# A change to a kernel

A Trainium2 kernel in raw Bass. Each change is traced through the code before it is run; then its result is given, and at the end why.

## The inputs

From the reference program:

~~~python
D_MODEL = 2048
BATCH = 1
SEQ = 256
DEPTH = 1
CHUNK = 64
EPS = 1e-6
M_HEADS = 8
M_HEAD_DIM = D_MODEL // M_HEADS
M_WIDTH = M_HEADS * M_HEAD_DIM
M_CONV = 4
A_HEADS = 8
A_QK_DIM = D_MODEL // (2 * A_HEADS * 2) * 2
A_V_DIM = 2 * A_QK_DIM
A_QK_WIDTH = A_HEADS * 2 * A_QK_DIM
A_WIDTH = A_HEADS * A_V_DIM
Q_BLOCK = 128
ALIBI_SLOPES = 2.0 ** (-8.0 * np.arange(1, A_HEADS + 1) / A_HEADS)
D_FF = 5632
FF_CONV = 3
IN_SIZES = (2 * M_WIDTH,
            M_WIDTH,
            M_WIDTH,
            2 * M_HEADS,
            A_QK_WIDTH,
            A_QK_WIDTH,
            A_WIDTH,
            2 * D_MODEL)
IN_TOTAL = int(sum(IN_SIZES))
IN_SPLITS = [int(s) for s in np.cumsum(IN_SIZES)[:-1]]
kernel_name = 'hybrid_mlstm_diffattn_convffn'
_drawn_inputs = setup_inputs
def setup_inputs(seed: int = 0) -> dict:
    key = jax.random.key(seed)
    ks = jax.random.split(key, 24)
    f32 = jnp.float32
    def nrm(k, shape, scale):
        return jax.random.normal(k, shape, f32) * scale
    def gain(k, n):
        return 1.0 + nrm(k, (DEPTH, n), 0.02)
    b_i = nrm(ks[3], (DEPTH, M_HEADS), 0.1)
    b_f = jnp.linspace(3.0, 6.0, M_HEADS, dtype=f32)[None, :] + nrm(ks[4], (DEPTH, M_HEADS), 0.1)
    return {
        'x': nrm(ks[0], (BATCH, SEQ, D_MODEL), 1.0),
        'g_pre_mix': gain(ks[1], D_MODEL),
        'w_in': nrm(ks[2], (DEPTH, D_MODEL, IN_TOTAL), D_MODEL ** -0.5),
        'b_gates': jnp.concatenate([b_i, b_f], axis=-1),
        'm_conv_w': nrm(ks[5], (DEPTH, M_CONV, 2 * M_WIDTH), M_CONV ** -0.5),
        'm_conv_b': nrm(ks[6], (DEPTH, 2 * M_WIDTH), 0.02),
        'm_head_norm': gain(ks[7], M_WIDTH),
        'lambda_q1': nrm(ks[8], (DEPTH, A_QK_DIM), 0.1),
        'lambda_k1': nrm(ks[9], (DEPTH, A_QK_DIM), 0.1),
        'lambda_q2': nrm(ks[10], (DEPTH, A_QK_DIM), 0.1),
        'lambda_k2': nrm(ks[11], (DEPTH, A_QK_DIM), 0.1),
        'a_head_norm': gain(ks[12], A_WIDTH),
        'w_branch_m': nrm(ks[13], (DEPTH, M_WIDTH, D_MODEL), M_WIDTH ** -0.5),
        'w_branch_a': nrm(ks[14], (DEPTH, A_WIDTH, D_MODEL), A_WIDTH ** -0.5),
        'w_out': nrm(ks[15], (DEPTH, D_MODEL, D_MODEL), D_MODEL ** -0.5),
        'g_post_mix': gain(ks[16], D_MODEL),
        'g_pre_ffn': gain(ks[17], D_MODEL),
        'w_up': nrm(ks[18], (DEPTH, D_MODEL, 2 * D_FF), D_MODEL ** -0.5),
        'ffn_conv_w': nrm(ks[19], (DEPTH, FF_CONV, 2 * D_FF), FF_CONV ** -0.5),
        'ffn_conv_b': nrm(ks[20], (DEPTH, 2 * D_FF), 0.02),
        'w_down': nrm(ks[21], (DEPTH, D_FF, D_MODEL), D_FF ** -0.5),
        'g_post_ffn': gain(ks[22], D_MODEL),
    }
def setup_inputs(seed=0):
    import zlib
    import numpy as np
    out = dict(_drawn_inputs(seed))
    spreads = {}
    factors = {'m_conv_b': 8.0,
     'm_head_norm': 6.09,
     'a_head_norm': 4.23,
     'g_post_mix': 3.504,
     'g_pre_ffn': 3.415,
     'ffn_conv_b': 3.428,
     'g_post_ffn': 4.887}
    for name, (base, spread) in spreads.items():
        noise = np.random.default_rng([zlib.crc32(name.encode()), seed]).standard_normal(out[name].shape)
        drawn = base * np.exp(spread * noise) if base else spread * noise
        out[name] = __import__('jax').numpy.asarray(drawn.astype(out[name].dtype))
    for name, factor in factors.items():
        out[name] = (out[name] * factor).astype(out[name].dtype)
    return out
~~~

## The kernel

This version passes the check below. Parts that the changes do not touch are left out, as marked.

~~~python
from contextlib import ExitStack
import numpy as np
import concourse.bass as bass
from concourse import mybir
F32 = mybir.dt.float32
F32R = mybir.dt.float32r
ALU = mybir.AluOpType
ACT = mybir.ActivationFunctionType
AX_X = mybir.AxisListType.X
ds = bass.ds
P = 128
T = 256
TB = T // P
D = 2048
KT = D // P
HEADS = 8
HD = D // HEADS
QKD = 128
DFF = 5632
# ... lines 20 to 29 left out
RING = 4
UNIT = 1024
PITCH = UNIT + 32
LOOKAHEAD = 3
UNITS_CHUNK = KT // 2
TURNS_MIX, U_MIX = 4, 8 * UNITS_CHUNK
TURNS_BR, U_BR = 4, 3 * UNITS_CHUNK
TURNS_OUT, U_OUT = KT // 4, 8
TURNS_UP, U_UP = DFF // 512, 2 * UNITS_CHUNK
TURNS_DOWN, U_DOWN = FT // 4, 8
BASE_MIX = 0
BASE_BR = BASE_MIX + TURNS_MIX * U_MIX
BASE_OUT = BASE_BR + TURNS_BR * U_BR
BASE_UP = BASE_OUT + TURNS_OUT * U_OUT
BASE_DOWN = BASE_UP + TURNS_UP * U_UP
UNITS = BASE_DOWN + TURNS_DOWN * U_DOWN
def away(u):
    return u % RING * PITCH
# ... lines 48 to 51 left out
def home_mix(u):
    return level_h(u) if u % U_MIX // UNITS_CHUNK in (2, 5) else away(u)
C_GPM, C_GMH, C_GAH, C_GPF = 0, 16, 32, 48
C_GB = 64
# ... lines 56 to 62 stand in the diff
PIECES = ((0, 0, HALF), (0, HALF, HALF), (1, 0, HALF), (1, HALF, HALF // 2), (1, HALF + HALF // 2, HALF // 2))
PIECES_EARLY = (0, 1, 3)
ROW_PIECES = ((0, 0, HALF), (0, HALF, HALF)) + tuple((1, c, HALF // 2) for c in range(0, D, HALF // 2))
QUARTER = D // 4
PIECES_OF = [[i for i, p in enumerate(PIECES) if p[0] == b] for b in range(TB)]
ROW_PIECES_OF = [[i for i, p in enumerate(ROW_PIECES) if p[0] == b] for b in range(TB)]
S_ID, S_ALIBI, S_TRI, S_SLOPE, S_ALL = 0, 128, 512, 640, 648
# ... lines 70 to 81 left out
def channel_rows(a):
# ... lines 83 to 85 left out
    rows = [a[n].reshape(-1, P) for n in ("g_pre_mix", "m_head_norm", "a_head_norm", "g_pre_ffn")]
# ... lines 87 to 89 left out
def build_layer(nc, x, w_in, w_branch_m, w_branch_a, w_out, g_post_mix, w_up, w_down, g_post_ffn,
# ... lines 91 to 97 left out
    with ctx:
        def sb(name, shape, dt=F32, stack=ctx):
            return stack.enter_context(nc.sbuf_tensor(name, shape, dt))
        def sem(name):
            return ctx.enter_context(nc.semaphore(name))
        raw = sb("raw", [P, RING, UNIT])
        w_hi = sb("w_hi", [P, RING * PITCH], F32R)
        w_lo = sb("w_lo", [P, RING * PITCH], F32R)
        sb("h_shift", [P, 16])
        h = sb("h", [P, 2 * KT * T + 16], F32R)
        h_hi, h_lo = (h[:, i * KT * T:(i + 1) * KT * T].rearrange("p (k t) -> p k t", t=T) for i in range(2))
        chan = sb("chan", [P, C_ALL])
        shp = sb("shp", [P, S_ALL])
        stat = sb("stat", [P, 16])
        terms = sb("terms", [P, 3, 4])
        ident = shp[:, S_ID:S_ID + P]
        mix = ExitStack()
        gm = sb("gm", [P, KT, T], stack=mix)
        hm_hi = sb("hm_hi", [P, KT, T], F32R, stack=mix)
# ... lines 117 to 145 left out
        x1 = sb("x1", [P, TB, D])
# ... lines 147 to 149 left out
        xn = sb("xn", [P, TB, D])
        gate = xn[:, 0, :].rearrange("p (t c) -> p t c", c=T)
        poly = xn[:, 1, :].rearrange("p (t c) -> p t c", c=T)
        ps = ctx.enter_context(nc.psum_tensor("ps", [P, 8, 512], F32))
        raw_loaded = [sem(f"raw_loaded{i}") for i in range(RING)]
        raw_free = sem("raw_free")
        hi_done = sem("hi_done")
        lo_done = raw_free
        pe_done = sem("pe_done")
        x_loaded = [sem(f"x_loaded{i}") for i in range(len(ROW_PIECES))]
# ... lines 160 to 165 left out
        x_ms = sem("x_ms")
        x_sum = sem("x_sum")
        x_rs = sem("x_rs")
# ... lines 169 to 174 stand in the diff
        gates_psum = sem("gates_psum")
        gates_lo = sem("gates_lo")
        gates_sb = sem("gates_sb")
# ... lines 178 to 227 left out
        gained = sem("gained")
# ... lines 229 to 237 left out
        val_read = sem("val_read")
        act_ready = sem("act_ready")
        fin_ready = sem("fin_ready")
# ... lines 241 to 247 stand in the diff
        gate_log, fT = gate_g[:, 768:1024], gate_g[:, 1024:1280]
        f_lo = neg_g[:].rearrange("p h t -> p (h t)")[F_ROW:F_ROW + HEADS, 1280:1536]
# ... lines 250 to 255 stand in the diff
            b, c0, n = PIECES[i]
            return tensor[:, b, c0:c0 + n]
        def row_piece(tensor, i):
            b, c0, n = ROW_PIECES[i]
            return tensor[:, b, c0:c0 + n]
        def ps_piece(i):
            b, c0, n = PIECES[i]
            return ps[:, 4 * b + c0 // 512:4 * b + (c0 + n) // 512, :].rearrange("p b c -> p (b c)")
        def rows_place(u, by_halves):
            return (u % 4, u // 4) if by_halves else (u // 2, u % 2)
        def last_split(u):
            if u < RING:
                return w_hi[:, level_ks(u):level_ks(u) + UNIT], w_lo[:, level_ks(u):level_ks(u) + UNIT]
            return h_units[0][:, u % RING, :], h_units[1][:, u % RING, :]
        def next_tile(u, first, last):
            if first:
                return {5: 4, 6: 5, 7: 6}.get(u)
            if last:
# ... lines 274 to 278 left out
        def _(sp):
            def load(n, slot, dst_src):
                sp.wait_ge(raw_free, n + 1)
                dst, src = dst_src
                sp.dma_start(dst, src).then_inc(raw_loaded[slot], 16)
# ... lines 284 to 302 left out
            for i in range(len(ROW_PIECES)):
                sp.dma_start(row_piece(gm_rows, i), row_piece(x_v, i)).then_inc(x_loaded[i], 16)
            sp.dma_start(v[:, 0, 0, 0:KT * 2 * HEADS], chan_rows[:, C_ALL:C_ALL + KT * 2 * HEADS]).then_inc(wif_loaded, 16)
# ... lines 306 to 321 left out
            for i in range(len(ROW_PIECES)):
                sp.wait_ge(fin_ready, i + 1)
                sp.dma_start(row_piece(out_v, i), row_piece(xn, i)).then_inc(stored, 16)
            sp.wait_ge(stored, 16 * len(ROW_PIECES))
        @block.gpsimd
        def _(pool):
# ... lines 328 to 332 left out
            def root(out_ap, in_ap, eps):
                n = out_ap.shape[1]
                nc.gpsimd.tensor_tensor(out_ap, in_ap, terms[:, eps, 0:n], ALU.add)
                pool.drain()
# ... lines 337 to 341 left out
            nc.gpsimd.memset(hm_hi[:, :, 0:P].bitcast(F32), 0.0).then_inc(wif_zero, 1)
# ... lines 343 to 347 left out
            def inverse_root(b, column, ready, count, out_column, done):
                pool.wait_ge(ready, count)
                nc.gpsimd.tensor_tensor(stat[:, out_column + b:out_column + b + 1], stat[:, column:column + 1],
                                        terms[:, 0, 0:1], ALU.pow).then_inc(done, 1)
# ... lines 352 to 356 left out
            src, dst = a0, a1
            for k in (1, 2, 4, 8, 16, 32, 64, 128):
                then(nc.gpsimd.tensor_tensor(dst[:, PADS:], src[:, PADS:], src[:, PADS - k:384 - k], ALU.add))
                src, dst = dst, src
# ... lines 361 to 363 left out
            src, dst = g0, g1
            for k in (1, 2, 4, 8, 16, 32, 64, 128):
# ... lines 366 to 368 left out
                src, dst = dst, src
# ... lines 370 to 382 left out
            with pool.Fori(0, TURNS_MIX) as g:
# ... lines 384 to 389 left out
                pool.drain()
                nc.gpsimd.tensor_tensor(ss[:, 8:12], ss[:, 8:12], den, ALU.add)
                pool.drain()
                root(ss[:, 12:16], ss[:, 8:12], 2).then_inc(m_rs, 1)
            for b in range(TB):
                inverse_root(b, S_MS + PIECES_OF[b][0], mix_sum, b + 1, S_RS, mix_rs)
                inverse_root(b, X_MS + ROW_PIECES_OF[b][0], x_sum, TB + b + 1, X_RS, x_rs)
            for b in range(TB):
                inverse_root(b, S_MS + PIECES_OF[b][0], mix_sum, TB + b + 1, S_RS, mix_rs)
        @block.scalar
        def _(scalar):
            def copy(out_ap, in_ap, scale=1.0):
                return nc.scalar.activation(out_ap, in_ap, ACT.Copy, scale=scale)
            def split(n4, n, slot, at):
                scalar.wait_ge(raw_loaded[slot], n4 * 16 + 16)
                scalar.wait_ge(pe_done, n + 1)
                copy(w_hi[:, at:at + UNIT], raw[:, slot, :]).then_inc(hi_done, 1)
            def split_ahead(turn, per_turn, base, u, home):
                u += LOOKAHEAD
# ... lines 409 to 424 stand in the diff
                                     accum_out=stat[:, column + i:column + i + 1]).then_inc(done, 1)
            nc.scalar.sem_inc(read_act, 2)
            nc.scalar.sem_inc(ga_read, 1)
            scalar.dma_start(shp[:, 0:S_ALIBI], consts[:, 0:S_ALIBI]).then_inc(ident_loaded, 16)
            scalar.dma_start(chan[:, 0:C_EARLY], chan_rows[:, 0:C_EARLY]).then_inc(chan_loaded, 16)
            for i in range(len(ROW_PIECES)):
                scalar.wait_ge(x_loaded[i], 16)
                squares(row_piece(gm_rows, i), i, ROW_PIECES[i], ha_hi[:].rearrange("p t c -> p (t c)"), X_MS, x_ms)
            scalar.wait_ge(wif_loaded, 16)
            scalar.wait_ge(wif_zero, 1)
# ... lines 435 to 443 stand in the diff
            scalar.dma_start(lams[:, 0:4 * QKD], lambdas.partition_broadcast(P)).then_inc(lam_loaded, 16)
            def gate_rows():
                scalar.wait_ge(gates_psum, 1)
                for part, row in ((iT, LO_ROW), (f_lo, LO_ROW + F_ROW)):
                    ins = nc.scalar.activation(part, ps[row:row + HEADS, 7, 0:T], ACT.Identity,
                                               bias=chan[row:row + HEADS, C_GB:C_GB + 1])
                ins.then_inc(gates_lo, 1)
            def gate_exponents():
                scalar.wait_ge(gates_sb, 1)
                nc.scalar.activation(gate_log, fT, ACT.Abs)
                scalar.drain()
# ... lines 455 to 457 left out
                scalar.drain()
# ... lines 459 to 461 left out
            def conv_terms(g, c, pair, dst, tiles):
                for t in tiles:
                    tile = g * 4 + (t + (KT if c == 4 else 0))
                    nc_in = ps[:, 2 * pair + t // 2, t % 2 * T:t % 2 * T + T]
                    ins = nc.scalar.activation(dst[:, t, :], nc_in, ACT.Identity, bias=chan[:, ds(tile + C_MCB, 1)],
                                               scale=chan[:, ds(tile + (C_MCW + 96), 1)])
# ... lines 468 to 477 stand in the diff
                        copy(qT[:], banks(0, 2, T)).then_inc(read_act, 1)
                    if u == 15:
                        scalar.wait_ge(pe_done, g * U_MIX + units_done(u))
                        copy(kT[:], banks(2, 2, T)).then_inc(read_act, 1)
                    if u == 23:
                        scalar.wait_ge(pe_done, g * U_MIX + units_done(u))
                        copy(v[:, :, :, 0:HD], ps[:, 0:2, :].rearrange("p b (j c) -> p b j c", j=2)).then_inc(read_act, 1)
# ... lines 485 to 493 left out
                    if u == 25:
                        scalar.wait_ge(a_probT, g + 1)
                        copy(attnT[:], ps[:, 4:6, 0:384]).then_inc(a_probT_sb, 1)
# ... lines 497 to 510 left out
                    if u in (31, 32, 39, 40):
# ... lines 512 to 514 left out
                        if t0 == 0:
                            scalar.wait_ge(pe_done, g * U_MIX + units_done(u))
# ... lines 517 to 529 left out
                    if u == 47:
                        scalar.wait_ge(pe_done, g * U_MIX + units_done(u))
                        copy(v[:, :, :, 0:HD], ps[:, 2:4, :].rearrange("p b (j c) -> p b j c", j=2)).then_inc(read_act, 1)
# ... lines 533 to 541 left out
                    if u == 55:
                        scalar.wait_ge(pe_done, g * U_MIX + units_done(u))
# ... lines 544 to 551 left out
                    if u == 63:
                        scalar.wait_ge(pe_done, g * U_MIX + units_done(u))
# ... lines 554 to 557 left out
            with scalar.Fori(0, TURNS_BR) as g:
                for u in range(U_BR):
                    split_ahead(g, U_BR, BASE_BR, u, away)
                    if u == 7:
                        scalar.wait_ge(pe_done, g * U_BR + units_done(BASE_BR + u))
                        scalar.wait_ge(y_ready, g + 1)
                        nc.scalar.activation(ga[:], banks(4, 2, T), ACT.Tanh, scale=0.5).then_inc(ga_read, 1)
            def split_last(first_unit, u):
                n = first_unit + u
                scalar.wait_ge(raw_loaded[u % RING], n // RING * 16 + 16)
                if u < RING:
                    scalar.wait_ge(pe_done, n + 1)
                copy(last_split(u)[0], raw[:, u % RING, :]).then_inc(hi_done, 1)
            def rows_phase(turns, per_turn, base, src, scale, src_ready, then_load, rest=None):
                for k in range(RING):
                    copy(ks_hi[:, k:k + 1, :], src[:, k:k + 1, :], scale=scale).then_inc(ks_h, 1)
                if rest:
                    rest()
                def turn(g, first, last):
                    for u in range(per_turn):
# ... lines 578 to 585 left out
                        if k:
                            copy(ks_hi[:, k % RING:k % RING + 1, :], src[:, ds(g * 4 + k, 1), :], scale=scale).then_inc(ks_h, 1)
# ... lines 588 to 591 left out
            def load_residual():
                scalar.dma_start(x1[:], x_v).then_inc(xres_loaded, 16)
# ... lines 594 to 597 left out
            def output_squares(i, phase):
                if i in PIECES_EARLY:
                    scalar.wait_ge(piece_done, phase * len(PIECES_EARLY) + PIECES_EARLY.index(i) + 1)
                else:
                    last = (BASE_UP, UNITS)[phase] - 1
                    scalar.wait_ge(pe_done, units_done(last if i == len(PIECES) - 1 else last - RING))
                squares(ps_piece(i), i, PIECES[i], act_flat, S_MS, ms_piece)
            def residual_squares(i):
                scalar.wait_ge(x1_ready, i + 1)
                squares(row_piece(x1, i), i, ROW_PIECES[i], act_flat[:, TB * D:], X_MS, x_ms)
            def first_up_split(u):
                scalar.wait_ge(raw_loaded[u], BASE_UP // RING * 16 + 16)
                copy(w_hi[:, away(u):away(u) + UNIT], raw[:, u, :]).then_inc(hi_done, 1)
# ... lines 611 to 615 left out
            first_up_split(0)
            first_up_split(1)
            output_squares(3, 0)
            output_squares(4, 0)
# ... lines 620 to 626 stand in the diff
                    ins = nc.scalar.activation(dst[:, t, :], ps[:, 2 * pair + t // 2, t % 2 * T:t % 2 * T + T], ACT.Identity,
                                               bias=chan[:, ds(tile + C_FCB, 1)], scale=chan[:, ds(tile + (C_FCW + 176), 1)])
                    if t % 2:
                        ins.then_inc(up_bias, 1)
            def value_terms(g):
                scalar.wait_ge(pe_done, g * U_UP + units_done(BASE_UP + U_UP - 1))
                up_terms(g, FT, 1, gate[:, 4:8, :])
            def up_turn(g, first):
                for u in range(U_UP):
                    if u or not first:
                        split_ahead(g, U_UP, BASE_UP, u, away)
                    if u == 0 and not first:
                        value_terms(g - 1)
                    if u == 7:
                        scalar.wait_ge(pe_done, g * U_UP + units_done(BASE_UP + u))
# ... lines 642 to 660 left out
        def _(vec):
            def stt(out_ap, in0, scalar, in1, op0, op1):
                return nc.vector.scalar_tensor_tensor(out=out_ap, in0=in0, scalar=scalar, in1=in1, op0=op0, op1=op1)
            def split(n, slot, at):
                vec.wait_ge(hi_done, n + 1)
                nc.vector.tensor_tensor(w_lo[:, at:at + UNIT], raw[:, slot, :],
                                        w_hi[:, at:at + UNIT].bitcast(F32), ALU.subtract).then_inc(lo_done, 1)
            def split_ahead(turn, per_turn, base, u, home):
                u += LOOKAHEAD
                split(turn * per_turn + (base + u), u % RING, home(u))
            def norm_tiles(count, gain, between):
# ... lines 672 to 693 stand in the diff
                    nc.vector.tensor_scalar(quarter_of(dst, b, q), quarter_of(src, b, q), stat[:, X_RS + b:X_RS + b + 1], None,
                                            ALU.mult).then_inc(xn_ready, 1)
            mean_square(ROW_PIECES_OF[0], X_MS, x_ms, 0, x_sum)
            normed(0, gm_rows, gm_rows, 0)
            mean_square(ROW_PIECES_OF[1], X_MS, x_ms, 0, x_sum)
            vec.wait_ge(wif_h, 1)
            for col, c0 in ((0, 0), (F_ROW, HEADS)):
# ... lines 701 to 711 stand in the diff
                nc.vector.tensor_tensor(fT, ps[F_ROW:F_ROW + HEADS, 7, 0:T], f_lo, ALU.add).then_inc(gates_sb, 1)
            lams = on[:].rearrange("p a b c -> p (a b c)")
            def lambda_dots():
                nc.vector.tensor_scalar(chan[:, C_GMH:C_GMH + KT], chan[:, C_GMH:C_GMH + KT], 0.5, None, ALU.mult)
                nc.vector.tensor_scalar(chan[:, C_GAH:C_GAH + KT], chan[:, C_GAH:C_GAH + KT], 1.0 - LAM_INIT, None,
# ... lines 717 to 719 left out
                vec.drain()
                nc.vector.reduce_sum(lam[:, 0:2], lams[:, 512:768].rearrange("p (a c) -> p a c", a=2), AX_X).then_inc(lam_dots, 1)
            def lambda_full():
                vec.wait_ge(lam_exp, 1)
                stt(lam[:, 2:3], lam[:, 1:2], -LAM_INIT, lam[:, 0:1], ALU.add, ALU.subtract)
# ... lines 725 to 729 left out
            def conv_taps(g, c, pair, dst, tiles, taps, first_tile, weight, stride):
                for j in range(1, taps):
                    for t in tiles:
                        tile = g * 4 + (first_tile + t)
                        off = t % 2 * T
                        ins = stt(dst[:, t, j:], ps[:, 2 * pair + t // 2, off:off + T - j],
                                  chan[:, ds(tile + (weight + (taps - 1 - j) * stride), 1)], dst[:, t, j:], ALU.mult, ALU.add)
                    if j < taps - 1:
                        vec.drain()
# ... lines 739 to 750 stand in the diff
                        vec.wait_ge(a_score, g * 2 + (j + 1))
                        stt(prob[:, 2 * j:2 * j + 2, :], alibi, shp[:, ds(g * 2 + (S_SLOPE + j), 1)],
                            ps[:, 4 + 2 * j:6 + 2 * j, 0:384], ALU.mult, ALU.add)
                        vec.drain()
                        nc.vector.reduce_max(mx[:, j, 0, :], prob[:, 2 * j:2 * j + 2, 0:128], AX_X)
                        nc.vector.reduce_max(mx[:, j, 1, :], prob[:, 2 * j:2 * j + 2, 128:384], AX_X)
                        vec.drain()
                        nc.vector.tensor_scalar(mx[:, j, :, :], mx[:, j, :, :], -SCALE_A, None, ALU.mult).then_inc(a_max, 1)
                    if u in (21, 23):
# ... lines 760 to 762 left out
                        vec.drain()
# ... lines 764 to 766 left out
                        vec.drain()
# ... lines 768 to 785 left out
                    if u in (31, 33, 39, 41):
# ... lines 787 to 791 left out
                        if t0 == 2:
                            vec.drain().then_inc(read_dve, 1)
                    if u in (35, 44):
                        dst = (qT if u == 35 else kT)[:].rearrange("p t c -> p (t c)")
                        vec.wait_ge(conv_tanh, g * 2 + (1 if u == 35 else 2))
                        stt(dst, flat[:, 0:4 * T], 1.0, dst, ALU.add, ALU.mult).then_inc(qk_ready, 1)
                    if u == 44:
                        vec.drain()
# ... lines 800 to 823 left out
                    if u == 59:
                        vec.wait_ge(m_onT, g + 1)
                        vec.wait_ge(read_act, g * 6 + 7)
                        stt(flat[:, 0:4 * T].rearrange("p (a b) -> p a b", a=2), og[:].rearrange("p (a t) c -> p a (t c)", a=2),
                            1.0, ps[:, 4:6, :], ALU.add, ALU.mult).then_inc(m_gated, 1)
# ... lines 829 to 840 left out
            def branch_sum(g):
                vec.wait_ge(pe_done, g * U_BR + units_done(BASE_BR + U_BR - 1))
                vec.wait_ge(ga_read, g + 2)
                stt(halves(y_tmp[:]), halves(ga[:]), 1.0, ps[:, 2:4, :], ALU.add, ALU.mult).then_inc(ba_read, 1)
                vec.drain()
                nc.vector.tensor_tensor(y[:, ds(g * 4, 4), :], y[:, ds(g * 4, 4), :], y_tmp[:], ALU.add).then_inc(y_ready, 1)
            def branch_turn(g, last):
                for u in range(U_BR):
                    split_ahead(g, U_BR, BASE_BR, u, away)
                    if u == 15:
                        vec.wait_ge(pe_done, g * U_BR + units_done(BASE_BR + u))
                        vec.wait_ge(read_act, 6 * TURNS_MIX + 2)
                        stt(halves(y[:, ds(g * 4, 4), :]), halves(gm[:, ds(g * 4, 4), :]), 1.0, ps[:, 0:2, :],
                            ALU.add, ALU.mult).then_inc(bm_read, 1)
# ... lines 855 to 859 left out
            def split_last(first_unit, u):
                vec.wait_ge(hi_done, first_unit + u + 1)
                hi, lo = last_split(u)
                nc.vector.tensor_tensor(lo, raw[:, u % RING, :], hi.bitcast(F32), ALU.subtract).then_inc(lo_done, 1)
            def rows_phase(turns, per_turn, base, src, scale, tiles_before, rest, late_rest=None):
                def lo(k, slot, count):
                    vec.wait_ge(ks_h, count)
                    stt(ks_lo[:, slot:slot + 1, :], src[:, k, :], scale, ks_hi[:, slot:slot + 1, :].bitcast(F32),
                        ALU.mult, ALU.subtract).then_inc(ks_done, 1)
# ... lines 869 to 887 left out
            def gain_piece(i, phase):
                b, c0, n = PIECES[i]
                vec.wait_ge(ms_piece, phase * len(PIECES) + i + 1)
                nc.vector.tensor_tensor(piece(xn, i), ps_piece(i), gpost[:, 0, c0:c0 + n], ALU.mult).then_inc(gained, 1)
            def residual(b, phase, dst, done):
                vec.drain()
                vec.wait_ge(mix_rs, TB * phase + b + 1)
                for i in ROW_PIECES_OF[b]:
                    stt(row_piece(dst, i), row_piece(xn, i), stat[:, S_RS + b:S_RS + b + 1], row_piece(x1, i),
                        ALU.mult, ALU.add).then_inc(done, 1)
# ... lines 898 to 901 left out
            mean_square(PIECES_OF[0], S_MS, ms_piece, 0, mix_sum)
            residual(0, 0, x1, x1_ready)
            mean_square(ROW_PIECES_OF[0], X_MS, x_ms, len(ROW_PIECES), x_sum)
            gain_piece(2, 0)
            split(BASE_UP, 0, away(0))
            gain_piece(3, 0)
            normed(0, xn, x1, TB, range(2))
# ... lines 909 to 918 stand in the diff
            def value_tail(g):
                vec.wait_ge(up_bias, g * 4 + 4)
                conv_taps(g, 1, 1, gate[:, 4:8, :], (2, 3), 3, FT, C_FCW, 88).then_inc(val_read, 1)
                vec.drain()
                stt(act[:, ds(g * 4, 4), :], gate[:, 0:4, :], 0.5, gate[:, 4:8, :], ALU.mult, ALU.mult).then_inc(act_ready, 1)
            def up_turn(g, first):
                for u in range(U_UP):
                    if u or not first:
                        split_ahead(g, U_UP, BASE_UP, u, away)
                    if u == 0 and not first:
                        value_head(g - 1)
                    if u == 2 and not first:
# ... lines 931 to 935 left out
                    if u == 11:
                        vec.wait_ge(gate_sq, g + 1)
                        nc.vector.tensor_scalar(poly[:, 0:4, :], poly[:, 0:4, :], 0.044715, 1.0, ALU.mult, ALU.add)
                        vec.drain()
# ... lines 940 to 946 left out
            rows_phase(TURNS_DOWN, U_DOWN, BASE_DOWN, act, 1.0, KT, lambda: value_head(TURNS_UP - 1),
                       lambda: value_tail(TURNS_UP - 1))
            vec.wait_ge(gpost_loaded, 32)
            for b in range(TB):
                for i in PIECES_OF[b][:-1]:
                    gain_piece(i, 1)
                mean_square(PIECES_OF[b], S_MS, ms_piece, len(PIECES), mix_sum)
                gain_piece(PIECES_OF[b][-1], 1)
                residual(b, 1, xn, fin_ready)
        @block.tensor
        def _(pe):
            def three(out_ap, stat_hi, stat_lo, mov_hi, mov_lo, start, stop):
                nc.tensor.matmul(out_ap, stat_hi, mov_hi, start=start, stop=False, skip_group_check=True)
                nc.tensor.matmul(out_ap, stat_hi, mov_lo, start=False, stop=False, skip_group_check=True)
# ... lines 961 to 975 stand in the diff
                    c = level_h(u) + kk * 512
                    for b in range(TB):
                        last = three(ps[:, 2 * pair + b, :], h_hi[:, k, b * P:(b + 1) * P], h_lo[:, k, b * P:(b + 1) * P],
# ... lines 979 to 1009 stand in the diff
                        out_ap = place(b)
                        last = nc.tensor.matmul(out_ap, weights[:, part * P:(part + 1) * P],
                                                v[:, s, j, 0:out_ap.shape[1]], start=i == 0, stop=i == len(parts) - 1)
                return last
            def heads_out():
                for t in range(4):
                    for b in range(TB):
                        last = nc.tensor.transpose(ps[:, 4 + t // 2, t % 2 * T + b * P:t % 2 * T + (b + 1) * P],
                                                   on[:, b, t // 2, t % 2 * P:(t % 2 + 1) * P], ident)
# ... lines 1019 to 1037 stand in the diff
                    if u % UNITS_CHUNK == 0:
                        if c in (5, 6):
# ... lines 1040 to 1051 stand in the diff
                        pe.wait_ge(gates_sb, 1)
                        for j in range(2):
                            for m in range(2):
                                q, k = qT[:, 2 * j + m, :], kT[:, 2 * j + m, :]
                                bank = 4 + 2 * j + m
                                nc.tensor.matmul(ps[:, bank, 0:P], q[:, 0:P], k[:, 0:P], start=True, stop=True)
                                last = nc.tensor.matmul(ps[:, bank, P:P + T], q[:, P:T], k[:, 0:T], start=True, stop=True)
                            last.then_inc(a_score, 1)
                    if u == 24:
                        pe.wait_ge(a_prob, g * 2 + 2)
                        for j in range(2):
                            for b in range(3):
                                last = nc.tensor.transpose(ps[:, 4 + j, b * P:(b + 1) * P], prob[:, 2 * j, b * P:(b + 1) * P], ident)
                        last.then_inc(a_probT, 1)
                    if u == 27:
                        pe.wait_ge(a_probT_sb, g + 1)
                        pe.wait_ge(read_act, g * 6 + 5)
                        for j in range(2):
                            last = head_values(attnT[:, j, :], j, lambda b: ps[:, 6 + j, b * HD:(b + 1) * HD])
                        last.then_inc(a_num, 1)
# ... lines 1072 to 1074 left out
                    if u == 46:
                        pe.wait_ge(qk_ready, g * 2 + 2)
                        pe.wait_ge(a_done, g + 1)
                        for j in range(2):
                            for s in range(2):
                                for dt in range(2):
                                    last = nc.tensor.matmul(ps[:, 4 + j, (0, 256)[s]:(256, 384)[s]],
                                                            kT[:, 2 * j + dt, s * P:(s + 1) * P], qT[:, 2 * j + dt, s * P:T],
                                                            start=dt == 0, stop=dt == 1)
                        last.then_inc(m_score, 1)
                    if u == 51:
                        pe.wait_ge(m_at, g + 1)
                        pe.wait_ge(read_act, g * 6 + 6)
                        for j in range(2):
                            last = head_values(prob[:, 2 + j, :], j, lambda b: ps[:, 4 + 2 * j + b, 0:HD + 1])
                        last.then_inc(m_num, 1)
# ... lines 1091 to 1109 left out
            def rows_unit(u, b, first, last, banks=range(2)):
                kslot, half = rows_place(u, first or last)
                at = away(u) if first and u < LOOKAHEAD else level_ks(u)
                hi, lo = last_split(u) if last else (w_hi[:, at:at + UNIT], w_lo[:, at:at + UNIT])
# ... lines 1114 to 1124 left out
            def rows_phase(turns, per_turn, base, tiles_before, bank_waits):
                def waits(g, u, first, last=False):
# ... lines 1127 to 1129 left out
                    if half == 0:
                        pe.wait_ge(ks_done, g * 4 + (tiles_before + k + 1))
                    ready(g * per_turn + (base + u))
                def turn(g, first):
                    for u in range(per_turn):
                        waits(g, u, first)
                        for b in range(TB):
                            ins = rows_unit(u, b, first, False)
                        ins.then_inc(pe_done, 1)
# ... lines 1139 to 1141 left out
                for i, (b, c0, n) in enumerate(PIECES):
                    banks = range(c0 % HALF // 512, (c0 % HALF + n) // 512)
                    for u in range(c0 // HALF * RING, (c0 // HALF + 1) * RING):
# ... lines 1145 to 1147 left out
                        if i not in PIECES_EARLY:
                            ins.then_inc(pe_done, 1)
                    if i in PIECES_EARLY:
                        ins.then_inc(piece_done, 1)
            def out_banks(half):
                if half == 0:
                    pe.wait_ge(ga_read, TURNS_BR + 1)
                    pe.wait_ge(bm_read, TURNS_BR + 1)
                    pe.wait_ge(m_on, TURNS_MIX)
# ... lines 1157 to 1177 stand in the diff
                up_turn(g, False)
            def down_banks(half):
                pe.wait_ge(*((gate_read, 2 * TURNS_UP + 1) if half == 0 else (val_read, TURNS_UP + 1)))
            rows_phase(TURNS_DOWN, U_DOWN, BASE_DOWN, KT, down_banks)
# ... lines 1182 to 1199 left out
~~~

## The check

Each version is built for the chip and then run in the instruction-level simulator with its race detector on. The run must end, and the outputs must be finite and agree with the reference within bounds. A version can fail by a data race, a semaphore race, a deadlock, NaN or inf, wrong values, a read of memory that it has not written, or a refusal by the build. The simulator fills memory that was never written with NaN and refuses most reads of bytes that still belong to an earlier tile.

## Change 1, to the kernel above

~~~diff
--- before.py
+++ after.py
@@ -56,7 +56,7 @@
 C_MCW, C_MCB = 65, 193
 C_FCW, C_FCB = 225, 489
 C_ALL = 577
-C_EARLY = 65
+C_EARLY = 128
 F_ROW, LO_ROW = 32, 64
 X_MS, X_RS, S_MS, S_RS = 0, 6, 8, 13
 HALF = D // 2
@@ -169,6 +169,8 @@
         xn_ready = sem("xn_ready")
         h_psum = sem("h_psum")
         h_hi_done = sem("h_hi_done")
+        first_hi = sem("first_hi")
+        first_lo = sem("first_lo")
         h_done = sem("h_done")
         wif_h = sem("wif_h")
         wif_ready = sem("wif_ready")
@@ -241,7 +243,7 @@
         stored = sem("stored")
         block = ctx.enter_context(nc.Block())
         def tile_bank(k):
-            return (2, 3, 4, 5, 6, 2, 3, 4)[k // 2]
+            return 7 if k == 0 else (2, 3, 4, 5, 6, 2, 3, 4)[k // 2]
         gate_a = og[:].rearrange("p t c -> p (t c)")[0:HEADS, :]
         gate_g = neg_g[:].rearrange("p h t -> p (h t)")[0:HEADS, :]
         iT = gate_a[:, 768:1024]
@@ -250,6 +252,12 @@
         wif_raw = v[:, 0, 0, 0:KT * 2 * HEADS].rearrange("p (k c) -> p k c", c=2 * HEADS)
         gm_rows = gm[:].rearrange("p (b k) t -> p b (k t)", b=TB)
         h_units = [h[:, 16 + i * KT * T:16 + (i + 1) * KT * T].rearrange("p (s c) -> p s c", c=UNIT) for i in range(2)]
+        def ends_group(k):
+            return k == 0 or k % 2 == 1
+        def begins_group(k):
+            return k == 1 or k % 2 == 0
+        def groups_with(count, k):
+            return count // KT * 9 + (k + 1 if k < 2 else k // 2 + 2)
         def quarter_of(tensor, b, q):
             return tensor[:, b, q * QUARTER:(q + 1) * QUARTER]
         def piece(tensor, i):
@@ -409,16 +417,21 @@
                 split(turn * (per_turn // RING) + (base + u) // RING, turn * per_turn + (base + u), u % RING, home(u))
             def banks(lo, n, k):
                 return ps[:, lo:lo + n, :].rearrange("p b (t c) -> p (b t) c", c=k)
-            def norm_tiles(count, gain, between=None, at=0):
+            def norm_tiles(count, gain, between):
                 for k in range(KT):
-                    if k == at and between:
-                        between()
-                    if k % 2 == 0:
-                        scalar.wait_ge(h_psum, (count + k) // 2 + 1)
+                    if k in between:
+                        between[k]()
+                    if begins_group(k):
+                        scalar.wait_ge(h_psum, groups_with(count, k))
                     ins = copy(h_hi[:, k, :], ps[:, tile_bank(k), k % 2 * T:k % 2 * T + T],
                                scale=chan[:, gain + k:gain + k + 1])
-                    if k % 2:
+                    if ends_group(k):
                         ins.then_inc(h_hi_done, 1)
+            def split_first():
+                scalar.wait_ge(raw_loaded[0], 16)
+                scalar.wait_ge(pe_done, 1)
+                copy(w_hi[:, away(0):away(0) + 512], raw[:, 0, 0:512]).then_inc(first_hi, 1)
+                copy(w_hi[:, away(0) + 512:away(0) + UNIT], raw[:, 0, 512:UNIT]).then_inc(hi_done, 1)
             def squares(src, i, place, scratch, column, done):
                 b, c0, n = place
                 nc.scalar.activation(scratch[:, b * D + c0:b * D + c0 + n], src, ACT.Square, scale=float(D) ** -0.5,
@@ -435,9 +448,8 @@
             copy(hm_hi[:, :, 0:HEADS], wif_raw[:, :, 0:HEADS])
             copy(hm_hi[:, :, F_ROW:F_ROW + HEADS], wif_raw[:, :, HEADS:]).then_inc(wif_h, 1)
             scalar.wait_ge(chan_loaded, 16)
-            norm_tiles(0, C_GPM, lambda: split(0, 0, 0, away(0)), 6)
-            split(0, 1, 1, away(1))
-            split(0, 2, 2, away(2))
+            norm_tiles(0, C_GPM, {2: split_first, 4: lambda: split(0, 1, 1, away(1)), 6: lambda: split(0, 2, 2, away(2)),
+                                  12: lambda: split(0, 3, 3, away(3))})
             scalar.dma_start(chan[:, C_EARLY:C_ALL], chan_rows[:, C_EARLY:C_ALL]).then_inc(chan_loaded, 16)
             scalar.dma_start(shp[:, S_ALIBI:S_ALL], consts[:, S_ALIBI:S_ALL]).then_inc(tables_loaded, 16)
             lams = on[:].rearrange("p a b c -> p (a b c)")
@@ -468,10 +480,11 @@
                 ins.then_inc(conv_bias, 1)
             def mix_turn(g, first):
                 for u in range(U_MIX):
-                    split_ahead(g, U_MIX, BASE_MIX, u, home_mix)
-                    if first and u == 1:
+                    if u or not first:
+                        split_ahead(g, U_MIX, BASE_MIX, u, home_mix)
+                    if first and u == 8:
                         gate_rows()
-                    if first and u == 4:
+                    if first and u == 11:
                         gate_exponents()
                     if u == 7:
                         scalar.wait_ge(pe_done, g * U_MIX + units_done(u))
@@ -620,7 +633,7 @@
             first_up_split(2)
             for i in ROW_PIECES_OF[1]:
                 residual_squares(i)
-            norm_tiles(KT, C_GPF, lambda: first_up_split(3), 10)
+            norm_tiles(KT, C_GPF, {10: lambda: first_up_split(3)})
             def up_terms(g, first_tile, pair, dst):
                 for t in range(4):
                     tile = g * 4 + (first_tile + t)
@@ -672,22 +685,27 @@
                 for k in range(KT):
                     if k in between:
                         between[k]()
-                    if k % 2 == 0:
-                        vec.wait_ge(h_hi_done, (count + k) // 2 + 1)
+                    if begins_group(k):
+                        vec.wait_ge(h_hi_done, groups_with(count, k))
                     stt(h_lo[:, k, :], ps[:, tile_bank(k), k % 2 * T:k % 2 * T + T], chan[:, gain + k:gain + k + 1],
                         h_hi[:, k, :].bitcast(F32), ALU.mult, ALU.subtract).then_inc(h_done, 1)
             nc.vector.sem_inc(raw_free, RING)
             for starts_at_one in (m_gated, y_ready, bm_read, ba_read, gate_read, val_read, act_ready):
                 nc.vector.sem_inc(starts_at_one, 1)
-            def mean_square(pieces, column, ready, before, done):
+            def partial_sum(pieces, column, ready, before, j):
                 first = stat[:, column + pieces[0]:column + pieces[0] + 1]
-                for i in pieces[1:-1]:
-                    vec.wait_ge(ready, before + i + 1)
-                    nc.vector.tensor_scalar(first, first, stat[:, column + i:column + i + 1], None, ALU.add)
-                    vec.drain()
+                vec.wait_ge(ready, before + pieces[j] + 1)
+                nc.vector.tensor_scalar(first, first, stat[:, column + pieces[j]:column + pieces[j] + 1], None, ALU.add)
+                vec.drain()
+            def full_sum(pieces, column, ready, before, done):
+                first = stat[:, column + pieces[0]:column + pieces[0] + 1]
                 i = pieces[-1]
                 vec.wait_ge(ready, before + i + 1)
                 nc.vector.tensor_scalar(first, first, stat[:, column + i:column + i + 1], EPS, ALU.add, ALU.add).then_inc(done, 1)
+            def mean_square(pieces, column, ready, before, done):
+                for j in range(1, len(pieces) - 1):
+                    partial_sum(pieces, column, ready, before, j)
+                full_sum(pieces, column, ready, before, done)
             def normed(b, dst, src, count, quarters=range(4)):
                 vec.wait_ge(x_rs, count + b + 1)
                 for q in quarters:
@@ -701,11 +719,17 @@
                 ins = nc.vector.tensor_tensor(hm_hi[:, :, LO_ROW + col:LO_ROW + col + HEADS], wif_raw[:, :, c0:c0 + HEADS],
                                               hm_hi[:, :, col:col + HEADS].bitcast(F32), ALU.subtract)
             ins.then_inc(wif_ready, 1)
-            normed(1, gm_rows, gm_rows, 0)
+            normed(1, gm_rows, gm_rows, 0, range(2))
             vec.wait_ge(chan_loaded, 16)
-            norm_tiles(0, C_GPM, {6: lambda: split(0, 0, away(0))})
-            split(1, 1, away(1))
-            split(2, 2, away(2))
+            def split_first():
+                normed(1, gm_rows, gm_rows, 0, range(2, 4))
+                for c, hi, lo, n in ((0, first_hi, first_lo, 1), (512, hi_done, lo_done, 1)):
+                    at = away(0) + c
+                    vec.wait_ge(hi, n)
+                    nc.vector.tensor_tensor(w_lo[:, at:at + 512], raw[:, 0, c:c + 512], w_hi[:, at:at + 512].bitcast(F32),
+                                            ALU.subtract).then_inc(lo, 1)
+            norm_tiles(0, C_GPM, {2: split_first, 4: lambda: split(1, 1, away(1)), 6: lambda: split(2, 2, away(2)),
+                                  12: lambda: split(3, 3, away(3))})
             def gate_sums():
                 vec.wait_ge(gates_lo, 1)
                 nc.vector.tensor_tensor(iT, ps[0:HEADS, 7, 0:T], iT, ALU.add)
@@ -739,12 +763,12 @@
                 return ins
             def mix_turn(g, first):
                 for u in range(U_MIX):
-                    split_ahead(g, U_MIX, BASE_MIX, u, home_mix)
-                    if first and u == 2:
+                    if u or not first:
+                        split_ahead(g, U_MIX, BASE_MIX, u, home_mix)
+                    if first and u == 9:
                         gate_sums()
-                    if first and u == 3:
                         lambda_dots()
-                    if first and u == 6:
+                    if first and u == 13:
                         lambda_full()
                     if u in (18, 20):
                         j = (u - 18) // 2
@@ -909,10 +933,18 @@
             mean_square(PIECES_OF[1], S_MS, ms_piece, 0, mix_sum)
             gain_piece(4, 0)
             residual(1, 0, x1, x1_ready)
-            normed(0, xn, x1, TB, range(2, 4))
-            mean_square(ROW_PIECES_OF[1], X_MS, x_ms, len(ROW_PIECES), x_sum)
-            normed(1, xn, x1, TB)
-            norm_tiles(KT, C_GPF, {at: (lambda u=u: split(BASE_UP + u, u, away(u))) for u, at in ((1, 4), (2, 6), (3, 10))})
+            residual_sums = ROW_PIECES_OF[1], X_MS, x_ms, len(ROW_PIECES)
+            normed(0, xn, x1, TB, range(2, 3))
+            partial_sum(*residual_sums, 1)
+            normed(0, xn, x1, TB, range(3, 4))
+            partial_sum(*residual_sums, 2)
+            full_sum(*residual_sums, x_sum)
+            normed(1, xn, x1, TB, range(2))
+            def second_split():
+                split(BASE_UP + 1, 1, away(1))
+                normed(1, xn, x1, TB, range(3, 4))
+            norm_tiles(KT, C_GPF, {2: lambda: normed(1, xn, x1, TB, range(2, 3)), 4: second_split,
+                                   6: lambda: split(BASE_UP + 2, 2, away(2)), 8: lambda: split(BASE_UP + 3, 3, away(3))})
             def value_head(g):
                 vec.wait_ge(up_bias, g * 4 + 3)
                 conv_taps(g, 1, 1, gate[:, 4:8, :], (0, 1), 3, FT, C_FCW, 88)
@@ -961,15 +993,16 @@
                 return nc.tensor.matmul(out_ap, stat_lo, mov_hi, start=False, stop=stop, skip_group_check=True)
             def ready(n):
                 pe.wait_ge(lo_done, n + 1 + RING)
-            def unit_channels(u, pair, a_hi_t, a_lo_t):
-                for kk in range(2):
+            def unit_channels(u, pair, a_hi_t, a_lo_t, rows=range(2)):
+                for kk in rows:
                     k = 2 * (u % UNITS_CHUNK) + kk
                     for t in range(4):
                         c = away(u) + kk * 512 + t * P
                         last = three(ps[:, 2 * pair + t // 2, t % 2 * T:t % 2 * T + T],
                                      w_hi[:, c:c + P], w_lo[:, c:c + P], a_hi_t[:, k, :], a_lo_t[:, k, :],
                                      start=k == 0 and t % 2 == 0, stop=k == KT - 1)
-                last.then_inc(pe_done, 1)
+                if 1 in rows:
+                    last.then_inc(pe_done, 1)
             def unit_tokens(u, pair):
                 for kk in range(2):
                     k = 2 * (u % UNITS_CHUNK) + kk
@@ -979,31 +1012,31 @@
                                      w_hi[:, c:c + 512], w_lo[:, c:c + 512],
                                      start=k == 0, stop=k == KT - 1)
                 last.then_inc(pe_done, 1)
-            EARLY, WARM, KEEP_WARM = 10, 8, 44
+            EARLY, FIRST = 10, 8
             def tile(src, count, k, b):
-                if k % 4 == 0:
+                if k % 4 == 0 or k == 1:
                     pe.wait_ge(xn_ready, count // KT * 8 + 4 * b + k // 4 + 1)
                 ins = nc.tensor.transpose(ps[:, tile_bank(k), k % 2 * T + b * P:k % 2 * T + (b + 1) * P],
                                           src[:, b, k * P:(k + 1) * P], ident)
-                if b and k % 2:
+                if b and ends_group(k):
                     ins.then_inc(h_psum, 1)
-            def early_tiles(src, count):
-                for k in range(EARLY):
-                    if count and k in (4, 8):
-                        pe.wait_ge(gained, 3 if k == 4 else 4)
-                    if count and k == WARM:
-                        for i in range(KEEP_WARM):
-                            again = i % WARM
-                            nc.tensor.transpose(ps[:, tile_bank(again), again % 2 * T:again % 2 * T + P],
-                                                src[:, 0, again * P:(again + 1) * P], ident)
-                    tile(src, count, k, 0)
-                for k in range(EARLY):
-                    tile(src, count, k, 1)
+            def again(src, times):
+                for i in range(times):
+                    k = 1 + i % (FIRST - 1)
+                    nc.tensor.transpose(ps[:, tile_bank(k), k % 2 * T:k % 2 * T + P], src[:, 0, k * P:(k + 1) * P], ident)
             def late_tiles(src, count, k):
                 pe.wait_ge(h_done, count + k - EARLY + 2)
                 for kk in (k, k + 1):
                     tile(src, count, kk, 0)
                     tile(src, count, kk, 1)
+            def tiles_before(src, count, u):
+                if u == 1:
+                    for k in range(FIRST, EARLY):
+                        tile(src, count, k, 1)
+                    late_tiles(src, count, 10)
+                if u == 2:
+                    late_tiles(src, count, 12)
+                    late_tiles(src, count, 14)
             def head_values(weights, j, place):
                 for b, parts in ((0, ((0, 0),)), (1, ((1, 0), (2, 1)))):
                     for i, (part, s) in enumerate(parts):
@@ -1019,19 +1052,19 @@
                 return last
             nc.tensor.sem_inc(pe_done, RING)
             pe.wait_ge(ident_loaded, 16)
-            early_tiles(gm_rows, 0)
+            for i in range(18):
+                nc.tensor.transpose(ps[:, 0, 0:P], ident, ident)
+            for k in range(EARLY):
+                tile(gm_rows, 0, k, 0)
+            again(gm_rows, 8)
+            for k in range(FIRST):
+                tile(gm_rows, 0, k, 1)
             pe.wait_ge(wif_ready, 1)
-            for k in range(KT):
-                if k in (2, 4, 6):
-                    late_tiles(gm_rows, 0, 8 + k)
-                if k == 6:
-                    ready(0)
-                    unit_channels(0, 0, h_hi, h_lo)
+            def gate_tile(k):
                 pe.wait_ge(h_done, k + 1)
                 nc.tensor.matmul(ps[:, 7, 0:T], hm_hi[:, k, 0:P], h_hi[:, k, :], start=k == 0, stop=False, skip_group_check=True)
-                last = nc.tensor.matmul(ps[:, 7, 0:T], hm_hi[:, k, 0:P], h_lo[:, k, :], start=False, stop=k == KT - 1,
+                return nc.tensor.matmul(ps[:, 7, 0:T], hm_hi[:, k, 0:P], h_lo[:, k, :], start=False, stop=k == KT - 1,
                                         skip_group_check=True)
-            last.then_inc(gates_psum, 1)
             for g in range(TURNS_MIX):
                 for u in range(U_MIX):
                     c = u // UNITS_CHUNK
@@ -1040,12 +1073,23 @@
                             pe.wait_ge(read_dve, g * 2 + (c - 4))
                         else:
                             pe.wait_ge(read_act, g * 6 + (c + 1 if c < 5 else 6))
-                    if g or u:
-                        ready(g * U_MIX + (BASE_MIX + u))
-                        if c in (2, 5):
-                            unit_tokens(u, c % 2)
-                        else:
-                            unit_channels(u, c % 2, h_hi, h_lo)
+                    if g == 0 and u < UNITS_CHUNK:
+                        tiles_before(gm_rows, 0, u)
+                        for k in (2 * u, 2 * u + 1):
+                            last = gate_tile(k)
+                        if u == UNITS_CHUNK - 1:
+                            last.then_inc(gates_psum, 1)
+                    if g == 0 and u == 0:
+                        pe.wait_ge(first_lo, 1)
+                        unit_channels(0, 0, h_hi, h_lo, range(0, 1))
+                        ready(0)
+                        unit_channels(0, 0, h_hi, h_lo, range(1, 2))
+                        continue
+                    ready(g * U_MIX + (BASE_MIX + u))
+                    if c in (2, 5):
+                        unit_tokens(u, c % 2)
+                    else:
+                        unit_channels(u, c % 2, h_hi, h_lo)
                     if u == 17:
                         pe.wait_ge(read_act, g * 6 + 4)
                         pe.wait_ge(m_gated, g + 1)
@@ -1157,21 +1201,27 @@
                 else:
                     pe.wait_ge(ba_read, TURNS_BR + 1)
             rows_phase(TURNS_OUT, U_OUT, BASE_OUT, 0, out_banks)
-            early_tiles(xn, KT)
+            for k in (*range(1, EARLY), 0):
+                if k in (4, 8, 0):
+                    pe.wait_ge(gained, {4: 3, 8: 4, 0: 5}[k])
+                if k == FIRST:
+                    again(xn, 44)
+                tile(xn, KT, k, 0)
+            for k in range(FIRST):
+                tile(xn, KT, k, 1)
             def up_turn(g, first):
                 for u in range(U_UP):
                     if u == 0:
                         pe.wait_ge(gate_read, g * 2 + 1)
                     if u == 8:
                         pe.wait_ge(val_read, g + 1)
+                    ready(g * U_UP + (BASE_UP + u))
                     if first and u < UNITS_CHUNK:
-                        pe.wait_ge(h_done, KT + 2 * u + 2)
-                    if first and u == 0:
-                        late_tiles(xn, KT, 10)
-                    if first and u == 1:
-                        late_tiles(xn, KT, 12)
-                        late_tiles(xn, KT, 14)
-                    ready(g * U_UP + (BASE_UP + u))
+                        tiles_before(xn, KT, u)
+                        for kk in range(2):
+                            pe.wait_ge(h_done, KT + 2 * u + kk + 1)
+                            unit_channels(u, 0, h_hi, h_lo, range(kk, kk + 1))
+                        continue
                     unit_channels(u, u // UNITS_CHUNK, h_hi, h_lo)
             up_turn(0, True)
             with pe.Fori(1, TURNS_UP) as g:
~~~

### Trace

1. Hunks in order.
- `C_EARLY` 65→128: the cut between the two `chan` DMAs.
- New semaphores `first_hi`, `first_lo`.
- `tile_bank(0)` becomes bank 7.
- Group helpers: 9 groups a norm on `h_psum`, `h_hi_done`.
- Scalar `norm_tiles` takes a dict; `split_first` halves unit 0.
- Scalar splits 0 to 3 at k=2, 4, 6, 12.
- Scalar `mix_turn` skips u=0 first; `gate_rows` at 8, `gate_exponents` at 11.
- Scalar FFN call in dict form, k=10.
- Vector `norm_tiles` counts; `mean_square` cut in two.
- Vector: `normed(1)` halved, `split_first`, splits at 4, 6, 12.
- Vector `gate_sums`, `lambda_dots` at 9, `lambda_full` at 13.
- Vector FFN: `normed` and sums interleaved, splits at 4, 6, 8.
- PE `unit_channels` gains `rows`.
- PE `tile`, `again`, `tiles_before`.
- PE start: 18 transposes into bank 0, `gate_tile` into bank 7.
- PE mix loop: gate tiles at u=0..7.
- PE FFN tile order 1..9, 0, and `up_turn`.

2. Group counts. `ends_group` holds for k=0, 1, 3, …, 15: nine increments. `groups_with(0, k)` gives 1, 2, 3, 6, 9 for k=0, 1, 2, 8, 14, and 10 to 18 with count 16. PE increments only at b=1, in ascending k (0..7, 8, 9, 10..15) in both norms. The counts match on all three engines. Scalar increments `h_hi_done` after its last read of a bank, so the vector read of that bank never overlaps it.

3. Bank 7 in the mix. Can `gate_tile(0)` overwrite tile 0 early? It starts with `pe.wait_ge(h_done, k + 1)`. `h_done` 1 comes from the vector `stt` on tile 0, which waited for `h_hi_done` 1 from the scalar copy, so both reads are complete. `start=k == 0` clears the bits. During u=0..7 PE otherwise writes banks 0, 1, 2, 3, 4, 6, so the group in bank 7 is undisturbed. The scores at u=17 reach bank 7 only after `gates_sb` 1.

4. Bank reuse. `late_tiles(10)` writes bank 2 after `h_done` 2 (tile 1), 12 writes bank 3 after 4, 14 writes bank 4 after 6. `again` rewrites tiles 1..7, b=0, before any `h_psum` increment, so no reader is active. Unit 8 writes banks 2, 3 after `gate_tile(15)` waited for `h_done` 16. The 18 transposes read the fp32 `ident` after `ident_loaded` and write bank 0. The Trainium skill, "PSUM — Partial Sum Buffer", states that matmuls start and complete in program order, so unit 0 with `start` at k=0, t=0 and 2 lands after them.

5. `xn_ready`, first norm. Vector gives 1..4 (b=0), 5, 6 before `norm_tiles`, and 7, 8 inside `split_first` at k=2. PE needs 5 and 6 for tiles 0..7 at b=1, 7 for tile 8, 8 for tile 12. Vector reaches k=2 with `h_hi_done` 2, which needs only 5. No cycle forms.

6. Unit 0 in halves. Scalar writes `w_hi[0:512]` (`first_hi`), then `[512:1024]` (`hi_done` 1). Vector subtracts each half behind the matching wait. PE row 0 reads columns 0..511 after `first_lo`, row 1 reads 512..1023 after `ready(0)`, `lo_done` 5. `pe_done` is incremented once, by `range(1, 2)`. Can the reload of `raw[:, 0]` pass the first subtract? The load of unit 4 waits for `raw_free` 5, raised on completion of the second subtract. The same skill page calls the vector queue strict FIFO and warns only against increments on sequencer instructions; this one sits on an engine instruction issued behind the first. The first copy is covered by `first_hi`. The order of the first vector read rests on that FIFO.

7. Mix progress by hand.
- u=0: `h_done` 2, `first_lo`, `lo_done` 5, all from vector k≤2.
- u=1: tiles 8..11 issued, `h_done` 4, `ready(1)` from vector k=4.
- u=2: tiles 12..15 behind `h_done` 6, `ready(2)` from k=6.
- u=3: `ready(3)` from k=12, which needs tiles up to 11, already issued; scalar `split(0, 3, 3, …)` needs `pe_done` 4, given by `sem_inc(pe_done, RING)`.
- u=4: `ready(4)` needs both `norm_tiles` finished and `pe_done` 5; both hold.
- u=7: `h_done` 16, then `gates_psum`.
With u=0 skipped, `split_ahead` starts at unit 4, so each unit is split once. The `continue` skips no printed `u ==` branch; lines 1091 to 1109 are left out.

8. Gates. Scalar u=8 splits unit 11 (`pe_done` 12, eight units) and then waits for `gates_psum`, already raised. Vector u=9 needs `hi_done` 13 from scalar u=9, then `gates_lo`. Scalar u=11 waits for `gates_sb`, which depends on nothing later. `lambda_dots` now neighbours `gate_sums`: one touches `iT`, `fT`, `f_lo` and bank 7, the other `chan[:, 16:48]`, `on` and `lam[:, 0:2]`, which are disjoint. The source of `lam_exp` is left out.

9. `chan`. The second DMA covers 128..576, disjoint from the first. It is issued after scalar read tile 15, which follows `h_done` 6, so the vector wait for `chan_loaded` 16 has passed and only the first DMA can meet it.

10. FFN banks. Pieces 0..4 occupy banks 0-1, 2-3, 4-5, 6, 7. Tile 1 (bank 2) waits for `xn_ready` 9 through `k == 1`, behind `residual(0)` and its drain. Tile 4 waits for `gained` 3, tile 8 for 4, tile 0 (bank 7) for 5. `gain_piece` itself waits for `ms_piece`, which covers the scalar read of each piece. `again(xn, 44)` stays in banks 2..5 and quarters 0, 1.

11. FFN vector order. `xn_ready` runs 9, 10, 11, 12, 13, 14, then 15 at k=2 and 16 at k=4, in quarter order. `partial_sum` waits for `x_ms` 10 and 11, `full_sum` for 12, the sequence of the old loop. `normed(1)` overwrites `xn[:, 1]` and reads `x1[:, 1]` after two drains and `x_rs` 4.

12. FFN progress. Vector k=8 waits for `hi_done` BASE_UP+4, which scalar raises only at k=10. Is this a cycle? Scalar needs `h_psum` 15 (tile 9). PE issues it at u=1 after `ready(BASE_UP+1)` (vector k=4), `h_done` 18 and `xn_ready` 15, none of which needs vector k=8. At u=2 PE needs `ready(+2)` from k=6, `xn_ready` 16 and `h_done` 22, all earlier than k=8. The chain resolves. Each row waits for `h_done` KT+2u+kk+1, its own tile, and `pe_done` rises once a unit.

13. Weighing. No printed line gives a count mismatch, a cycle or an unordered bank access, and the arithmetic is unchanged. The riskiest new access is the gate matmul over tile 0 in bank 7, closed by `pe.wait_ge(h_done, k + 1)`; next are the FFN tile 0, closed by `gained` 5, and the reload of `raw` slot 0 in step 6. The remaining doubt is a race there or in left-out gate code. The forecast is a pass.

Verdict before the run: it passes the check (chance of passing: 85 in 100).

### Result

The version passed the check. It also gave the right result on a Trainium2 chip.

## Why change 1 passed

A near version failed with a data race:

~~~text
PsumBankConflict: PSUM bank conflict (core 0): Activation READ(ps) and the earlier PE WRITE(ps) both use PSUM bank 2, partitions 0-31, and nothing orders them: the earlier instruction is PE instruction #38 and engine Activation is only synchronized with PE instructions through #37.
Prior Instruction I-5052 :  PE Matmult out=[dt.float32@ps_set+1408:[[4096, 128], [1, 128]]] in=[dt.float32@shp_set:[[648, 128], [1, 128]], dt.float32@gm_set+2176:[[4096, 128], [1, 128]]] start_tensor_calc=True stop_tensor_calc=True is_transpose=True tile_size=(128, 128) tile_position=(0, 0)  update:S[h_psum]++1
[cut]
~~~

From that version to this one:

~~~diff
--- before.py
+++ after.py
@@ -244,5 +244,5 @@
         block = ctx.enter_context(nc.Block())
         def tile_bank(k):
-            return (2, 3, 4, 5, 6, 2, 3, 4)[k // 2]
+            return 7 if k == 0 else (2, 3, 4, 5, 6, 2, 3, 4)[k // 2]
         gate_a = og[:].rearrange("p t c -> p (t c)")[0:HEADS, :]
         gate_g = neg_g[:].rearrange("p h t -> p (h t)")[0:HEADS, :]
@@ -1015,5 +1015,5 @@
             EARLY, FIRST = 10, 8
             def tile(src, count, k, b):
-                if k % 4 == 0:
+                if k % 4 == 0 or k == 1:
                     pe.wait_ge(xn_ready, count // KT * 8 + 4 * b + k // 4 + 1)
                 ins = nc.tensor.transpose(ps[:, tile_bank(k), k % 2 * T + b * P:k % 2 * T + (b + 1) * P],
@@ -1023,5 +1023,5 @@
             def again(src, times):
                 for i in range(times):
-                    k = i % FIRST
+                    k = 1 + i % (FIRST - 1)
                     nc.tensor.transpose(ps[:, tile_bank(k), k % 2 * T:k % 2 * T + P], src[:, 0, k * P:(k + 1) * P], ident)
             def late_tiles(src, count, k):
@@ -1202,7 +1202,7 @@
                     pe.wait_ge(ba_read, TURNS_BR + 1)
             rows_phase(TURNS_OUT, U_OUT, BASE_OUT, 0, out_banks)
-            for k in range(EARLY):
-                if k in (4, 8):
-                    pe.wait_ge(gained, 3 if k == 4 else 4)
+            for k in (*range(1, EARLY), 0):
+                if k in (4, 8, 0):
+                    pe.wait_ge(gained, {4: 3, 8: 4, 0: 5}[k])
                 if k == FIRST:
                     again(xn, 44)
~~~

The change ends a group after tile 0 alone (`ends_group`: `k == 0 or k % 2 == 1`), so `h_psum` reaches 1 while PE is about to write tile 1 at b=1. With the old `tile_bank`, tiles 0 and 1 both sit in bank 2. The scalar copy of tile 0 (columns 0..255) would then run beside the transpose into columns 384..511. The Trainium skill, "PSUM — Partial Sum Buffer", states that two engines on one bank and quadrant collide even at disjoint columns.

The near version shows this. Its message names an Activation read and PE instruction #38 in bank 2, with the reader synchronized only through #37. The printed instruction writes `ps_set+1408` (2·512+256+128) from `gm_set+2176` (2048+128) and raises `h_psum`, which is tile 1 at b=1. The reader is likely the copy of tile 0.

`return 7 if k == 0 else …` moves tile 0 out, so bank 2 holds only tile 1, read after `h_psum` 2. Before the change, `if b and k % 2` raised the count only once both tiles of a bank were written.

The other three hunks follow from bank 7: FFN tile 0 goes last behind `gained` 5, tile 1 takes the `xn_ready` wait through `k == 1`, and `again` skips tile 0. Their removal singly was not run.

The trace in hindsight. The forecast was right. Steps 2, 3 and 10 closed the group counts, the gate matmul over tile 0 (`h_done` 1) and the FFN reuse of bank 7 (`gained` 5). No step asked whether PE still writes the bank that scalar reads after `h_psum` 1, the risk that the move to bank 7 removes; step 13 ranked it nowhere.

Step 3 is right in "banks 0, 1, 2, 3, 4, 6": with `FIRST = 8`, tiles 6 and 7 in bank 5 are written before the loop, so that list stands. 

Steps 7 and 8 rested on left-out lines. The doubts of step 6 (`raw` slot 0) and the gate code raised no race in the simulator.

To carry over. When a change raises a PSUM-ready semaphore earlier, after part of a bank is written, map every later PE write to its bank and check that none that is not ordered behind the released reader shares the bank and quadrant that this reader starts on, disjoint columns included.
